# A change to a kernel

A Trainium2 kernel in raw Bass. Each change is traced through the code before it is run; then its result is given, and at the end why.

## The inputs

From the reference program:

~~~python
D_MODEL = 1024
BATCH = 1
SEQ = 256
DEPTH = 2
CHUNK = 64
Q_BLOCK = 128
HEAD_DIM = 64
N_HEADS_FOX = 6
N_HEADS_SB = 5
N_HEADS_DSA = 5
W_FOX = N_HEADS_FOX * HEAD_DIM
W_SB = N_HEADS_SB * HEAD_DIM
W_DSA = N_HEADS_DSA * HEAD_DIM
KV_LATENT = 128
N_IDX_HEADS = 4
IDX_DIM = 64
TOPK_MAX = 256
ROPE_THETA = 500000.0
ROPE_DIM = HEAD_DIM // 4
D_FF = 2816
N_BRANCH = 3
EPS = 1e-6
D_IN = 3 * W_FOX + N_HEADS_FOX + 3 * W_SB + W_DSA + KV_LATENT + N_IDX_HEADS * IDX_DIM + IDX_DIM + N_IDX_HEADS + N_BRANCH * D_MODEL
SWA_Q_HEADS = 8
SWA_KV_HEADS = 2
SWA_WINDOW = 128
MOBA_HEADS = 8
MOBA_BLOCK = 256
MOBA_TOPK = 3
MOBA_Q_CHUNK = 32
D_FF_2 = 4 * D_MODEL
ROPE_THETA_2 = 10000.0
NORM_EPS = 1e-6
NEG_INF = -1e30
SWA_Q_W = SWA_Q_HEADS * HEAD_DIM
SWA_KV_W = SWA_KV_HEADS * HEAD_DIM
MOBA_W = MOBA_HEADS * HEAD_DIM
IN_SPLITS = [SWA_Q_W, SWA_KV_W, SWA_KV_W, MOBA_W, MOBA_W, MOBA_W, D_MODEL, D_MODEL]
IN_W = int(sum(IN_SPLITS))
_drawn_inputs = setup_inputs
def setup_inputs(seed=0):
    out = dict(first_inputs(seed))
    for name, value in second_inputs(seed + 1).items():
        if name != "x":
            out[name + "_2"] = value
    return out
def setup_inputs(seed=0):
    import zlib
    import numpy as np
    out = dict(_drawn_inputs(seed))
    spreads = {}
    factors = {'g_kv_latent': 7.096,
     'g_idx_k': 3.031,
     'g_ffn2': 4.048,
     'g_final': 2.805,
     'rms_mix_2': 8.0,
     'q_norm_swa_2': 8.0,
     'k_norm_swa_2': 8.0,
     'q_norm_moba_2': 8.0,
     'k_norm_moba_2': 8.0,
     'swa_sinks_2': 8.0}
    for name, (base, spread) in spreads.items():
        noise = np.random.default_rng([zlib.crc32(name.encode()), seed]).standard_normal(out[name].shape)
        drawn = base * np.exp(spread * noise) if base else spread * noise
        out[name] = __import__('jax').numpy.asarray(drawn.astype(out[name].dtype))
    for name, factor in factors.items():
        out[name] = (out[name] * factor).astype(out[name].dtype)
    return out
~~~

## The kernel

This version passes the check below. Parts that the changes do not touch are left out, as marked.

~~~python
from contextlib import ExitStack
import numpy as np
import concourse.bass as bass
from concourse import mybir
ALU = mybir.AluOpType
ACT = mybir.ActivationFunctionType
AX = mybir.AxisListType
F32 = mybir.dt.float32
F32R = mybir.dt.float32r
I32 = mybir.dt.int32
P = 128
SEQ, D, LAYERS = 256, 1024, 2
NT = SEQ // P
KD = D // P
HD = 64
EPS = 1e-6
SCALE = HD ** -0.5
MASKED = -1e30
PICKED = -3e38
TOPK = min(256, SEQ // 4)
CHUNK = 64
WINDOW = 128
FF1 = 2816 // P
FOX, SB, DSA, IDX = 6, 5, 5, 4
ROPE1 = 8
BRANCH1, BRANCH2 = 3, 2
YT1 = 9
FF2 = 4096 // P
SWA, MOBA = 8, 8
ROPE2 = 32
W_IN2 = 2304
YT2 = 8
TA, TB = 16, 8
PROJ1 = [(16, 8)] * 8
GATE1 = [(16, 8)] * 8
UP1 = [(16, 8)] * 3
OUT = [(16, 8), (16, 8), (16, 0)]
PROJ2 = [(16, 8)] * 6
GATE2 = [(16, 8)] * 5 + [(8, 0)]
UP2 = [(16, 8), (16, 8), (16, 0)]
SLOTS1 = [(16, 8)] * FF1 + PROJ1 + GATE1 + UP1 + OUT + [(16, 8)] * FF1
# ... lines 42 to 47 stand in the diff
P2_G, P2_BADA, P2_QK, P2_SINK, P2_END = 0, 16, 64, 320, 328
ADA, MOD = 384, 6 * KD
ADA_CHUNKS = 6 * D // ADA // 2
C_ID, C_CAUSAL, C_STRICT, C_CHUNK, C_BAND, C_U, C_ROPE, C_INVF, C_END = (
    0, 128, 512, 896, 1280, 1664, 1920, 1952, 1984)
TWO_PI = (6.28125, 0.0019350051879882812, 3.0199159819567e-07)
def parts_before(slots, kind, n):
    return sum(1 for s in slots[:n] if s[kind])
class LayerSems:
    def __init__(self, sem, parity):
        def one(name):
            return sem(f"{name}_{parity}")
        self.ada_half = [one("ada_half_0"), one("ada_half_1")]
        self.hi_ready = [one("high_a_ready"), one("high_b_ready")]
        self.used = [one("used_a"), one("used_b")]
        self.group_done = one("group_done")
        self.low_copied = one("low_products_copied")
        self.up_added = one("up_sums_added")
        self.act_ready = one("act_ready")
        self.gated_ready = one("gated_ready")
        self.x_ready = one("x_ready")
        self.guess_ready = one("guess_ready")
        self.scale_ready = one("scale_ready")
        self.ms_ready = one("ms_ready")
        self.squares_ready = one("squares_ready")
        self.turned = one("turned")
        self.hhi_ready = one("hhi_ready")
        self.hlo_ready = one("hlo_ready")
        self.proj_copied = one("proj_copied")
        self.scores_ready = one("scores_ready")
        self.scores_taken = one("scores_taken")
        self.max_ready = one("max_ready")
        self.probs_ready = one("probs_ready")
# ... lines 81 to 84 left out
        self.pt_copied = one("pt_copied")
# ... lines 86 to 115 left out
class Walk:
    def __init__(self, slots, n0, count, group, groups_before):
        self.tiles = [(n, kind, i, i == slots[n][kind] - 1)
                      for n in range(n0, n0 + count) for kind in (0, 1) for i in range(slots[n][kind])]
# ... lines 120 to 122 left out
        for e in range(group - 1, len(self.tiles), group):
            n, kind, _, end = self.tiles[e]
# ... lines 125 to 130 left out
class Count:
# ... lines 132 to 139 left out
    def behind(self):
# ... lines 141 to 144 left out
def feed_forward_steps(eng, tiles, step, chain=None):
# ... lines 146 to 148 left out
    before = chain.n if chain else 0
# ... lines 150 to 155 left out
    if chain:
        assert chain.n - before == per, (chain.n - before, per)
        chain.loop = None
        chain.n = before + per * turns
# ... lines 160 to 183 left out
    kind, h = items[tick]
    return kind in HEADS + ("idx",) and h % 2 == 0 and tick + 1 < len(items) and items[tick + 1] == (kind, h + 1)
# ... lines 186 to 190 left out
def build(nc, a):
    with ExitStack() as ctx:
# ... lines 193 to 282 left out
        ident = consts[:, C_ID:C_ID + P]
# ... lines 284 to 286 left out
        ps = ctx.enter_context(nc.psum_tensor("psum", [P, 8, 512], F32))
# ... lines 288 to 302 left out
        def now():
            return sets[layer_at[0] % 2]
# ... lines 305 to 321 left out
        def _(sp):
# ... lines 323 to 331 left out
            for blk in (1, 2):
                slots = SL[blk]
                for l in range(LAYERS):
                    n0 = 0
                    for name, count in segments[blk]:
                        def load(j, p, n0=n0, name=name):
                            static = isinstance(j, int)
                            for kind in (0, 1):
# ... lines 340 to 342 left out
                                if not static:
                                    before = parts_before(slots, kind, n0) + j - 1
                                else:
                                    before = parts_before(slots, kind, n0 + j - 1) if n0 + j else -1
                                sp.wait_ge(lo_ready[kind], l * parts_before(slots, kind, len(slots))
                                           + before + (lo_before(blk, kind) + 2))
                                src = a[f"w{blk}_{name}_{'ab'[kind]}"]
                                sp.dma_start(raw[kind][:, p, 0:tiles * P],
                                             src[l, j, :, 0:tiles * P]).then_inc(land[kind][p], 16)
                        if name.startswith("ffn"):
# ... lines 353 to 356 left out
                            with sp.Fori(0, count // 2 - 1) as i:
                                for u in range(2):
                                    load(i * 2 + 2 + u, (n0 + u) % 2)
                        else:
                            for j in range(count):
                                load(j, (n0 + j) % 2)
                        n0 += count
# ... lines 364 to 371 left out
        def _(pool):
# ... lines 373 to 414 left out
        def turn_list(blk, order):
            return [[(i, source(blk, i), 64 if (blk, i) == (1, 6) else P) for i in pair] for pair in order]
# ... lines 417 to 434 left out
        PREP = ("ckv", "kv", "turn", "idx")
        G_AT = {1: Walk(SLOTS1, FF1 + 8, 8, KD, Walk(SLOTS1, FF1 + 4, 4, KD, 4).groups_after).groups_after,
                2: Walk(SLOTS2, 6, 6, KD, 6).groups_after}
        @block.tensor
        def _(pe):
            state = {}
            def mm3(out, l_hi, l_lo, r_hi, r_lo, start, stop):
                pe.matmul(out, l_hi, r_hi, start=start, stop=False, skip_group_check=True)
                pe.matmul(out, l_hi, r_lo, start=False, stop=False, skip_group_check=True)
                return pe.matmul(out, l_lo, r_hi, start=False, stop=stop, skip_group_check=True)
            def wait_part(l, blk, kind, n):
                slots = SL[blk]
                count = n if not isinstance(n, int) else parts_before(slots, kind, n + 1) - 1
                pe.wait_ge(lo_ready[kind], l * parts_before(slots, kind, len(slots))
                           + lo_before(blk, kind) + count + 3)
            def wait_ffn_part(l, blk, kind, n0, j):
                slots = SL[blk]
                pe.wait_ge(lo_ready[kind], l * parts_before(slots, kind, len(slots))
                           + lo_before(blk, kind) + parts_before(slots, kind, n0) + j + 3)
            def ada_rows(l, n0):
                sems = now()
                added, value = sems.x_ready, 2 * NT * l + 1
                if n0:
                    added, value = last_layer_sems().x_ready, 1
                def columns():
                    pe.wait_ge(sems.ada_lo_ready, 1 if n0 == 0 else 2)
                    pe.wait_ge(added, value)
                    for i in range(ADA_CHUNKS * ADA // P):
                        c = slice(i * P, (i + 1) * P)
                        pe.matmul(ps[:, 4, SEQ + 2 * i:SEQ + 2 * i + 2], ada_hi[:, c], ones_r[:, :], start=True, stop=False,
                                  skip_group_check=True)
                        m = pe.matmul(ps[:, 4, SEQ + 2 * i:SEQ + 2 * i + 2], ada_lo[:, c], ones_r[:, :], start=False, stop=True,
                                      skip_group_check=True)
                    m.then_inc(sems.ada_used, 1)
# ... lines 469 to 478 stand in the diff
                        m = pe.transpose(ps[:, k, t * P:(t + 1) * P], xn[:, t, k * P:(k + 1) * P], ident)
                        if t == NT - 1:
                            m.then_inc(now().turned, 1)
                state["h_waited"] = 0
                state["ada_copied"] = ada[1] if ada else None
            def need_h(k):
                if state["h_waited"] < k + 1:
                    state["h_waited"] = k + 1
                    pe.wait_ge(now().hlo_ready, KD * (state["norms"] - 1) + k + 1)
            def need_ada_bank():
                if state["ada_copied"]:
                    state["ada_copied"]()
                    state["ada_copied"] = None
            def feed_forward(l, blk, n0, tiles, gates, extra={}):
                state.setdefault("gated", 0)
                g0 = state["gated"]
                def gate_up(j, p):
                    if isinstance(j, int) and j == 1:
                        need_ada_bank()
                    wait_ffn_part(l, blk, 0, n0, j)
                    for m in range(gates):
                        for k in range(KD):
                            if isinstance(j, int) and j == 0:
                                need_h(k)
                            c = (m * KD + k) * P
                            bank = gates * p + m
                            if isinstance(j, int) and j == tiles - 1:
                                last_mm = mm3(ps[:, bank, 0:SEQ], whi[0][:, p, c:c + P], wlo[0][:, p, c:c + P],
                                              hhi[:, k, :], hlo[:, k, :], k == 0, k == KD - 1)
                                continue
                            pe.matmul(ps[:, bank, :], whi[0][:, p, c:c + P],
                                      hboth[:, k, :, :].rearrange("p a b -> p (a b)"),
                                      start=k == 0, stop=False, skip_group_check=True)
                            last_mm = pe.matmul(ps[:, bank, SEQ:2 * SEQ], wlo[0][:, p, c:c + P], hhi[:, k, :],
                                                start=False, stop=k == KD - 1, skip_group_check=True)
                    last_mm.then_inc(now().used[0], 1)
                def down(j, p, first_tile, last_tile):
                    wait_ffn_part(l, blk, 1, n0, j)
                    pe.wait_ge(now().gated_ready, g0 + j + 1)
                    for t in range(NT):
                        for h in range(2):
                            last_mm = mm3(ps[:, 4 + 2 * t + h, :], ghi[:, p, t * P:(t + 1) * P],
                                          glo[:, p, t * P:(t + 1) * P],
                                          whi[1][:, p, h * 512:(h + 1) * 512], wlo[1][:, p, h * 512:(h + 1) * 512],
                                          first_tile, last_tile)
                            if last_tile and (t, h) != (NT - 1, 1):
                                last_mm.then_inc(now().sums_ready, 1)
                    last_mm.then_inc(now().used[1], 1)
                def step(j, p, turn):
                    gate_up(j, p)
                    if not (isinstance(j, int) and j == 0):
                        down(j - 1, 1 - p, isinstance(j, int) and j == 1, False)
                    if turn is None and j in extra:
                        extra[j]()
                feed_forward_steps(pe, tiles, step)
                await_next_layer(pe, n0)
                down(tiles - 1, (tiles - 1) % 2, False, True)
                state["gated"] += tiles
            def enter(l, blk, tile):
# ... lines 538 to 545 left out
            def weight(tile):
                n, kind, i, _ = tile
                return whi[kind][:, n % 2, i * P:(i + 1) * P], wlo[kind][:, n % 2, i * P:(i + 1) * P]
            def gate_tile(l, blk, walk, g):
                if g >= 2:
                    pe.wait_ge(now().gate_copied, g - 1)
                for k in range(KD):
                    tile = walk.tiles[g * KD + k]
                    enter(l, blk, tile)
                    hi, lo = weight(tile)
                    m = mm3(ps[:, g % 2, 0:SEQ], hi, lo, hhi[:, k, :], hlo[:, k, :], k == 0, k == KD - 1)
                    finish(m, k == KD - 1, tile)
            def project_turned(l, blk, walk, count, copied_before):
                for g in range(count):
                    bank = (g + copied_before) % ROW_BANKS
                    pe.wait_ge(now().proj_copied, g + copied_before + 1 - ROW_BANKS)
                    for k in range(KD):
                        n, kind, _, _ = walk.tiles[g * KD + k]
                        need_h(k)
                        cols = (2, 1)[kind]
                        m_in = (g % 3) if kind == 0 else 0
                        if k == 0 and m_in == 0:
                            wait_part(l, blk, kind, n)
                        c = (k * cols + m_in) * P
                        m = mm3(ps[:, bank, 0:SEQ], whi[kind][:, n % 2, c:c + P], wlo[kind][:, n % 2, c:c + P],
                                hhi[:, k, :], hlo[:, k, :], k == 0, k == KD - 1)
                    if kind == 1 or m_in == 1:
                        m.then_inc(now().used[kind], 1)
                    else:
                        m.then_inc(now().group_done, 1)
            def project_rows(l, blk, n0, pairs, pairs_before):
                for pair in range(pairs_before, pairs_before + pairs):
                    for kind in (0, 1):
# ... lines 579 to 584 stand in the diff
                                if half == 0 and g == 4:
                                    need_ada_bank()
                                if half == 0 and g >= ROW_BANKS:
                                    pe.wait_ge(now().proj_copied, g + 1 - ROW_BANKS)
                                for i in range(KD // 2):
                                    k = half * (KD // 2) + i
                                    need_h(k)
                                    m = mm3(ps[:, g % ROW_BANKS, 0:w], hhi[:, k, t * P:(t + 1) * P],
                                            hlo[:, k, t * P:(t + 1) * P], whi[kind][:, n % 2, i * w:(i + 1) * w],
                                            wlo[kind][:, n % 2, i * w:(i + 1) * w], k == 0, k == KD - 1)
                                if t == NT - 1:
                                    m.then_inc(now().used[kind], 1)
                                elif half:
                                    m.then_inc(now().group_done, 1)
            def bank_free(items, tick):
                back = tick - 2
                if back >= 0:
                    kind = READ_BY[items[back][0]]
                    s = now().scores_taken if kind == "scores_taken" else now().prep_copied
                    pe.wait_ge(s, count_upto(items, back, lambda k: READ_BY[k] == kind))
                    if items[back][0] == "ckv":
                        pe.wait_ge(now().forget_rows_ready, 2)
            def score_operands(item):
                kind, h = item
                q, k_ = {"fox": lambda: (qk1[:, 0, h // 2, :], qk1[:, 1, h // 2, :]),
                         "sb": lambda: (qk1[:, 2, h // 2, :], qk1[:, 3, h // 2, :]),
                         "idx": lambda: (tt1[:, h // 2, :], tt1[:, 2, :]),
                         "dsa": lambda: (tt1[:, 4 + h // 2, :], tt1[:, 3, :]),
                         "swa": lambda: (tt2[:, h // 2, :], tt2[:, 4 + h // 4, :]),
                         "moba": lambda: (tt2[:, 6 + h // 2, :], tt2[:, 10 + h // 2, :])}[kind]()
                pb = HD * (h % 2)
                return q[pb:pb + HD, :], k_[pb:pb + HD, :]
            def forget_operands(item):
# ... lines 618 to 620 left out
            def scores(blk, items, ticks_):
                with_forget = items[ticks_[0]][0] == "fox"
                last = {}
                for tick in ticks_:
                    q, k_ = score_operands(items[tick])
                    pe.matmul(ps[:, SCORE_BANKS[tick % 2], 0:P], q[:, 0:P], k_[:, 0:P], start=True,
                              stop=not with_forget, skip_group_check=True)
                if with_forget:
                    for tick in ticks_:
                        pick_h, rows = forget_operands(items[tick])
                        pe.matmul(ps[:, SCORE_BANKS[tick % 2], 0:P], pick_h, rows[:, 0:P],
                                  start=False, stop=True, skip_group_check=True)
                for tick in ticks_:
                    q, k_ = score_operands(items[tick])
                    last[tick] = pe.matmul(ps[:, SCORE_BANKS[tick % 2], P:3 * P], q[:, P:SEQ], k_[:, 0:SEQ], start=True,
                                           stop=not with_forget, skip_group_check=True)
                if with_forget:
                    for tick in ticks_:
                        pick_h, rows = forget_operands(items[tick])
                        last[tick] = pe.matmul(ps[:, SCORE_BANKS[tick % 2], P:3 * P], pick_h, rows[:, 0:SEQ],
                                               start=False, stop=True, skip_group_check=True)
# ... lines 642 to 646 left out
            def item_scores(blk, items, tick):
# ... lines 648 to 653 left out
                need = TOKENS[blk].get(items[tick])
                if need:
                    pe.wait_ge(now().tokens_ready, need)
                if kind in ("kv", "idx", "dsa", "swa", "moba"):
                    before = max(i for i in range(tick) if items[i] and items[i][0] in PREP and items[i][0] != "idx")
                    pe.wait_ge(now().prep_copied, count_upto(items, before, lambda k: k in PREP))
# ... lines 660 to 664 left out
                bank = SCORE_BANKS[tick % 2]
                m = None
                if kind == "ckv":
                    for t in range(NT):
                        pe.transpose(ps[:, bank, t * P:(t + 1) * P], tok1[:, t, 3, 0:P], ident)
                    f = [fcol[:, t, :, :].rearrange("p a b -> p (a b)") for t in range(NT)]
                    pe.matmul(ps[:, bank, SEQ:2 * SEQ], f[0], consts[:, C_U:C_U + SEQ], start=True, stop=False,
                              skip_group_check=True)
                    m = pe.matmul(ps[:, bank, SEQ + P:2 * SEQ], f[1], consts[:, C_U:C_U + P], start=False, stop=True,
                                  skip_group_check=True)
                elif kind == "kv":
                    for t in range(NT):
                        m = pe.matmul(ps[:, bank, t * P:(t + 1) * P], kvt[:, t * P:(t + 1) * P],
                                      pr()[:, P1_WKV:P1_WKV + P], start=True, stop=True, skip_group_check=True)
                elif kind == "turn":
                    for i, src, w in TURNS[blk][h]:
                        for t in range(NT):
                            m = pe.transpose(ps[0:w, bank, (i % 2) * SEQ + t * P:(i % 2) * SEQ + (t + 1) * P],
                                             src(t), ident)
                m.then_inc(now().prep_ready, 1)
            def item_turn(blk, items, tick):
                if tick < 0 or tick >= len(items) or not items[tick] or items[tick][0] not in HEADS:
                    return
                e = count_upto(items, tick, lambda k: k in HEADS)
                pe.wait_ge(now().probs_ready, e)
                if e > 2:
                    pe.wait_ge(now().pt_copied, e - 2)
                s = (sm if blk == 1 else sm2)
                for b in range(3):
                    m = pe.transpose(ps[:, 4 + e % 2, b * P:(b + 1) * P], s[:, tick % 3, b * P:(b + 1) * P], ident)
                m.then_inc(now().pt_ready, 1)
            def item_values(blk, items, tick):
                if tick < 0 or tick >= len(items) or not items[tick] or items[tick][0] not in HEADS:
# ... lines 698 to 706 stand in the diff
                    if kind == "fox":
                        return tok1[:, t, 0, h * HD:(h + 1) * HD]
                    if kind == "sb":
                        return tok1[:, t, 1, h * HD:(h + 1) * HD]
                    if kind == "dsa":
                        return kvv[:, t, HD:2 * HD]
                    if kind == "swa":
                        return tok2[:, t, 640 + (h // 4) * HD:640 + (h // 4 + 1) * HD]
                    return tok2[:, t, 1792 + h * HD:1792 + (h + 1) * HD]
                pe.matmul(ps[:, bank, 0:HD], q[:, 0:P], v(0), start=True, stop=True, skip_group_check=True)
                pe.matmul(ps[:, bank, HD:2 * HD], q[:, P:2 * P], v(0), start=True, stop=False, skip_group_check=True)
                pe.matmul(ps[:, bank, HD:2 * HD], q[:, 2 * P:3 * P], v(1), start=False, stop=True,
                          skip_group_check=True).then_inc(now().pv_ready, 1)
            def ticks(l, blk, items, gates, walk):
                pe.wait_ge(now().proj_copied, 20 if blk == 1 else 12)
                if blk == 2:
                    pe.wait_ge(now().gain_copied, 2)
                for tick in range(len(items) + 3):
                    g = gate_of(blk, tick)
                    if g is not None:
                        gate_tile(l, blk, walk, g)
                    if tick < len(items) and items[tick]:
                        item_scores(blk, items, tick)
                    item_turn(blk, items, tick - 2)
                    item_values(blk, items, tick - 3)
            def turn_y(blk, tiles, heads):
                pe.wait_ge(now().y_done, heads)
                pe.wait_ge(now().gate_copied, 24 if blk == 1 else 16)
                y = y1 if blk == 1 else y2
                for i in range(tiles):
                    b = (i // 2) % 4
                    if i % 2 == 0 and i // 2 >= 4:
                        pe.wait_ge(now().ylo_ready, i // 2 - 3)
                    for t in range(NT):
                        m = pe.transpose(ps[:, b, (i % 2) * SEQ + t * P:(i % 2) * SEQ + (t + 1) * P],
                                         y[:, t, i * P:(i + 1) * P], ident)
# ... lines 743 to 748 stand in the diff
                        pe.wait_ge(now().up_taken, f - 3)
                    per = tiles // branches
                    for i in range(tiles):
                        tile = up_walk.tiles[f * tiles + i]
                        enter(l, blk, tile)
                        hi, lo = weight(tile)
                        br = i // per
                        bank = UP_BANKS[f % 4] + br // 2
                        m = mm3(ps[:, bank, (br % 2) * SEQ:(br % 2 + 1) * SEQ], hi, lo, yhi[:, i, :], ylo[:, i, :],
                                i % per == 0, i % per == per - 1)
                        finish(m, i == tiles - 1, tile)
                pe.wait_ge(now().up_taken, KD - 2)
                kt_ = 0
                for n in range(out_n0, out_n0 + 3):
                    for kind in (0, 1):
                        rows = SL[blk][n][kind] // KD
                        if rows:
                            wait_part(l, blk, kind, n)
                        if not rows:
                            continue
                        last_part = kt_ + rows == KD
                        if last_part:
                            pe.wait_ge(now().merged_ready, KD)
                        order = [(r, t, h) for r in range(rows) for t in range(NT) for h in range(2)]
                        if last_part:
                            order = [(r, t, h) for t in range(NT) for h in range(2) for r in range(rows)]
                        for r, t, h in order:
                            k = kt_ + r
                            if (t, h) == (0, 0) and not last_part:
                                pe.wait_ge(now().merged_ready, k + 1)
                            c = r * D + h * 512
                            m = mm3(ps[:, 4 + 2 * t + h, :], hhi[:, k, t * P:(t + 1) * P],
                                    hlo[:, k, t * P:(t + 1) * P], whi[kind][:, n % 2, c:c + 512],
                                    wlo[kind][:, n % 2, c:c + 512], k == 0, k == KD - 1)
                            if last_part and r == rows - 1 and (t, h) != (NT - 1, 1):
                                m.then_inc(now().sums_ready, 1)
                        kt_ += rows
                        m.then_inc(now().used[kind], 1)
            def spread_gain(bank, count):
                pe.wait_ge(now().diag_ready, count)
                pe.matmul(ps[:, bank, :], ones, diag[:, :, :].rearrange("p a b -> p (a b)"),
                          start=True, stop=True, skip_group_check=True).then_inc(now().spread, 1)
            pe.wait_ge(ident_in, 16)
            ada = None
            for blk in (1, 2):
                for l in range(LAYERS):
                    enter_layer(LAYERS * (blk - 1) + l)
                    state.clear()
                    if blk == 1:
                        norm(ada)
                        feed_forward(l, 1, 0, FF1, 2)
                        norm(ada_rows(l, 0))
                        pe.wait_ge(consts_in, 16)
                        project_rows(l, 1, FF1, 2, 0)
                        project_turned(l, 1, Walk(SLOTS1, FF1 + 4, 4, KD, 4), 12, 8)
                        pe.wait_ge(params_in[layer_at[0] % 2], 16 * (layer_at[0] // 2 + 1))
# ... lines 805 to 815 stand in the diff
                        project_rows(l, 2, 4, 1, 2)
                        spread_gain(7, 2)
# ... lines 818 to 824 stand in the diff
            enter_layer(0)
            chain = Count(act, now().act_chain)
            state = {}
            def seen(s, name, k=1):
                state[name] = state.get(name, 0) + k
                act.wait_ge(s, state[name])
            def split_high(l, blk, kind, n, p=None, j=None, n0=None):
                slots = SL[blk]
                if j is None:
                    if n >= len(slots) or not slots[n][kind]:
                        return
                    p, width = n % 2, slots[n][kind] * P
                    seq = sum(1 for i in range(n) if i % 2 == p and slots[i][kind])
                    reuse = parts_before(slots, kind, n - 1) if n >= 2 else 0
                else:
                    width = slots[n0][kind] * P
                    seq = sum(1 for i in range(n0) if i % 2 == 0 and slots[i][kind]) if p == 0 else \
                        sum(1 for i in range(n0) if i % 2 == 1 and slots[i][kind])
                    seq = seq + j[1]
                    reuse = parts_before(slots, kind, n0) + j[0] - 1
                if j is None and n < 2 and layer_at[0]:
                    last = SL[1 if layer_at[0] <= LAYERS else 2]
                    act.wait_ge(last_layer_sems().used[kind], parts_before(last, kind, len(last) - 1 + n))
                act.wait_ge(land[kind][p], l * (16 * per_layer(blk, kind, p)) + seq * 16
                            + (16 * landed_before(blk, kind, p) + 16))
                if not isinstance(reuse, int) or reuse > 0:
                    act.wait_ge(now().used[kind], reuse)
                act.activation(whi[kind][:, p, 0:width], raw[kind][:, p, 0:width], ACT.Copy).then_inc(now().hi_ready[kind], 1)
            def row_guesses(first=False):
                def square(t, h):
                    if not first:
                        seen(now().x_ready, "x")
                    c = slice(h * 512, (h + 1) * 512)
# ... lines 858 to 870 left out
            def norm(cols, shifts=None, between=None, after=None, first=False):
                row_guesses(first)
                if between:
                    between()
                for k in range(KD):
                    seen(now().turned, "turned")
                    act.activation(hhi[:, k, :], ps[:, k, 0:SEQ], ACT.Identity, scale=cols(k),
                                   bias=0.0 if shifts is None else shifts(k)).then_inc(now().hhi_ready, 1)
                if after:
                    after()
# ... lines 881 to 884 left out
            def feed_forward(l, blk, n0, tiles, gates, extra={}):
                e0 = tiles - 1 if blk == 1 and n0 else 0
                def step(j, p, i):
# ... lines 888 to 891 left out
                    if not closing:
                        act.activation(up_low[:, p, 0:gates, :], ps[:, gates * p:gates * (p + 1), SEQ:2 * SEQ],
                                       ACT.Copy).then_inc(now().low_copied, 1)
                    elif gates == 2:
# ... lines 896 to 898 left out
                    if gates == 2 and not closing:
# ... lines 900 to 917 left out
                if gates == 2:
                    act.preload_act_table_set("exp_and_others")
                feed_forward_steps(act, tiles, step)
                if gates == 2:
# ... lines 922 to 940 left out
            def project_rows(l, blk, n0, pairs, pairs_before, during={}):
                for pair in range(pairs_before, pairs_before + pairs):
                    n = n0 + 2 * (pair - pairs_before)
                    split_high(l, blk, 1, n + 1)
                    split_high(l, blk, 0, n + 2)
                    for kind in (0, 1):
                        w = (512, 256)[kind]
                        for t in range(NT):
                            g = 4 * pair + 2 * kind + t
                            if t == NT - 1:
                                mark = ("ab"[kind], parts_before(SL[blk], kind, n + 2))
                            else:
                                mark = ("g", 2 * pair + kind + 1)
                            if blk == 1:
                                out = tok1[:, t, 2 - 2 * pair:4 - 2 * pair, :].rearrange("p a b -> p (a b)")
                                out = out[:, kind * 512:kind * 512 + w]
                            else:
                                c = pair * 768 + kind * 512
                                out = tok2[:, t, c:c + w]
                            copy_projection(mark, out, ps[:, g % ROW_BANKS, 0:w], 1.0)
                        if kind == 0:
                            split_high(l, blk, 0, n + 3)
                            split_high(l, blk, 1, n + 2)
                            if pair in during:
                                during[pair]()
            def item_softmax(blk, items, tick):
                kind, h = items[tick]
                s = (sm if blk == 1 else sm2)[:, tick % 3, :]
                bank = SCORE_BANKS[tick % 2]
# ... lines 970 to 984 left out
            def item_early(blk, items, tick):
                kind, h = items[tick]
                bank = SCORE_BANKS[tick % 2]
# ... lines 988 to 992 left out
                elif kind in ("ckv", "kv", "turn", "idx"):
                    e = count_upto(items, tick, lambda k: k in ("ckv", "kv", "turn", "idx"))
                    act.wait_ge(now().prep_ready, e)
                    if kind == "ckv":
                        chain.also(act.activation(frow[:, :], ps[:, bank, SEQ:2 * SEQ], ACT.Copy))
                        act.activation(kvt[:, :], ps[:, bank, 0:SEQ], ACT.Identity,
                                       scale=pr()[:, P1_GKV:P1_GKV + 1]).then_inc(now().prep_copied, 1)
                    elif kind == "kv":
                        act.activation(kvv[:, :, :].rearrange("p t c -> p (t c)"), ps[:, bank, 0:SEQ],
                                       ACT.Copy).then_inc(now().prep_copied, 1)
                    elif kind == "idx":
                        if h >= 3:
                            act.wait_ge(now().index_added, h - 2)
                        act.activation(sm[:, tick % 3, :], ps[:, bank, 0:384], ACT.Relu).then_inc(now().prep_copied, 1)
                    else:
                        todo = TURNS[blk][h]
                        for q, (i, _, w) in enumerate(todo):
                            dst, scale = TURNED[blk](i)
                            m = act.activation(dst[0:w, :], ps[0:w, bank, (i % 2) * SEQ:(i % 2 + 1) * SEQ], ACT.Copy,
# ... lines 1012 to 1015 left out
            def item_copy(blk, items, tick):
# ... lines 1017 to 1020 left out
                act.activation((pts if blk == 1 else pts2)[:, e % 2, :], ps[:, 4 + e % 2, 0:384],
                               ACT.Copy).then_inc(now().pt_copied, 1)
# ... lines 1023 to 1032 left out
            def ticks(l, blk, items, gates, walk, n0):
                for tick in range(len(items) + 3):
# ... lines 1035 to 1041 left out
                    if g is not None:
                        gate_tile(blk, walk, g)
                        if g % 3 == 1 and g < gates - 2:
# ... lines 1045 to 1097 left out
            def gain_row(bank, h):
                seen(now().spread, "spread")
                act.activation(gtb[:, h * 512:(h + 1) * 512], ps[:, bank, :], ACT.Copy).then_inc(now().gain_copied, 1)
# ... lines 1101 to 1104 left out
            for blk in (1, 2):
                for l in range(LAYERS):
# ... lines 1107 to 1111 left out
                    if blk == 1:
                        act.wait_ge(params_in[layer_at[0] % 2], 16 * (layer_at[0] // 2 + 1))
                        norm(lambda k: pr()[:, P1_G + k:P1_G + k + 1], first=l == 0, **starts)
                        feed_forward(l, 1, 0, FF1, 2)
                        norm(lambda k: pr()[:, P1_G + 8 + k:P1_G + 9 + k])
# ... lines 1117 to 1122 left out
                        norm(lambda k: pr()[:, P1_G + 16 + k:P1_G + 17 + k], after=lambda: split_high(l, 1, 0, FF1 + 23))
                        feed_forward(l, 1, FF1 + 22, FF1, 2)
                    else:
# ... lines 1126 to 1129 left out
                        norm(lambda k: ncol[:, k:k + 1], lambda k: mod[:, k:k + 1], **starts)
# ... lines 1131 to 1138 left out
                        norm(lambda k: ncol[:, KD + k:KD + k + 1], lambda k: mod[:, 24 + k:25 + k],
# ... lines 1140 to 1142 left out
        def _(dve):
# ... lines 1144 to 1146 left out
            def seen(s, name, k=1):
                state[name] = state.get(name, 0) + k
                dve.wait_ge(s, state[name])
            def split_low(l, blk, kind, n, p=None, j=None, n0=None):
                slots = SL[blk]
                if j is None:
                    if n >= len(slots) or not slots[n][kind]:
                        return
                    p, width, count = n % 2, slots[n][kind] * P, parts_before(slots, kind, n + 1)
                else:
                    width, count = slots[n0][kind] * P, j + (parts_before(slots, kind, n0) + 1)
                dve.wait_ge(now().hi_ready[kind], count)
# ... lines 1159 to 1185 left out
            def norm(cols, shifts=None, between=None, after=None):
                for t in range(NT):
                    row_factor(t)
                    dve.tensor_scalar(xn[:, t, :], x[:, t, :], rstd[:, t:t + 1], None,
                                      ALU.mult).then_inc(now().scale_ready, 1)
                if between:
                    between()
                for k in range(KD):
                    seen(now().hhi_ready, "hhi")
                    high = hhi[:, k, :].bitcast(F32)
                    if shifts is None:
                        m = dve.scalar_tensor_tensor(hlo[:, k, :], ps[:, k, 0:SEQ], cols(k), high, ALU.mult, ALU.subtract)
                    else:
                        tmp = (fd, fq)[k % 2]
                        chain(dve.tensor_scalar(tmp[:, :], ps[:, k, 0:SEQ], cols(k), shifts(k), ALU.mult, ALU.add))
                        m = dve.tensor_tensor(hlo[:, k, :], tmp[:, :], high, ALU.subtract)
                    m.then_inc(now().hlo_ready, 1)
                if after:
                    after()
            def feed_forward(l, blk, n0, tiles, gates, extra={}):
                e0 = state.get("ffn", 0)
                s0 = tiles - 1 if e0 else 0
                chain.per = 12 if gates == 2 else 6
                f = 0 if n0 == 0 else 1
                def step(j, p, turn):
                    gated = fa if gates == 2 or p == 0 else fq
                    closing = turn is None and j == tiles - 1
                    if gates == 2:
                        c = f * ADA_CHUNKS + (0 if turn is None else turn + 1)
                        with_ada = turn is not None or j in (1, 2)
                        half = 1 - p
                        if with_ada:
                            dve.wait_ge(ada_in[half], l * (32 * ADA_CHUNKS) + c * 16 + 16)
                            if half:
                                dve.wait_ge(now().ada_half[0], c + 1)
                        def ada_part(k):
# ... lines 1222 to 1224 left out
                            w, cs = ada_w[:, half, k, :], csilu[:, half * 4 + k:half * 4 + k + 1]
                            if half == 0 and k == 0:
# ... lines 1227 to 1229 left out
                            if k < 3:
                                chain.also(m)
                                if k:
                                    chain.behind()
                            else:
                                m.then_inc(now().ada_half[half], 1)
                        wait = chain.behind if with_ada else (lambda: dve.wait_ge(now().dve_chain, chain.value()))
# ... lines 1237 to 1251 left out
                        if with_ada:
                            chain.behind()
# ... lines 1254 to 1257 left out
                        if with_ada:
                            chain.behind()
# ... lines 1260 to 1320 left out
            def gain_diagonals(g0, h):
# ... lines 1322 to 1324 left out
                dve.tensor_tensor(diag[:, :, :], ident.unsqueeze(1).broadcast_to([P, 4, P]),
                                  cols.unsqueeze(2).broadcast_to([P, 4, P]), ALU.mult).then_inc(now().diag_ready, 1)
            def row_splits(l, blk, n0, pair):
                n = n0 + 2 * pair
# ... lines 1329 to 1347 left out
            def item_early(blk, items, tick):
                kind, h = items[tick]
                s = (sm if blk == 1 else sm2)[:, tick % 3, :]
                bank = SCORE_BANKS[tick % 2]
                if kind in HEADS:
# ... lines 1353 to 1359 left out
                    if kind == "sb":
                        dve.tensor_tensor(s, ps[:, bank, 0:384], m, ALU.add).then_inc(now().scores_taken, 1)
# ... lines 1362 to 1364 left out
                    chain.also(dve.tensor_tensor_reduce(s[:, 0:P], ps[:, bank, 0:P], m[:, 0:P], 1.0, PICKED,
                                                        ALU.add, ALU.max, rowmax[:, tick, 0:1]))
                    dve.tensor_tensor_reduce(s[:, P:3 * P], ps[:, bank, P:3 * P], m[:, P:3 * P], 1.0, PICKED,
# ... lines 1368 to 1376 left out
                elif kind == "ckv":
                    dve.wait_ge(now().prep_copied, 1)
                    for r in (slice(32, 64), slice(96, P)):
                        dve.tensor_tensor(frow[r, :], ps[r, bank, SEQ:2 * SEQ], frow[r, :].bitcast(F32),
# ... lines 1381 to 1422 left out
            def ticks(l, blk, items, gates, n0):
                for tick in range(len(items) + 4):
                    g, before = gate_of(blk, tick), gate_of(blk, tick - 1)
# ... lines 1426 to 1431 left out
                    if before is not None and before % 3 == 1 and before < gates - 2:
                        split_low(l, blk, 0, n0 + before // 3 + 2)
# ... lines 1434 to 1464 left out
            def tokens1_forget():
# ... lines 1466 to 1473 left out
                chain(dve.tensor_reduce(folded_id[:, :], ident.rearrange("p (a b) -> p b a", b=32), AX.X, ALU.add))
# ... lines 1475 to 1495 left out
            def top_rounds(t, rounds):
                c = slice(0, P) if t == 0 else slice(P, 3 * P)
                for _ in range(rounds):
# ... lines 1499 to 1562 left out
            def merge(l, blk, walk, n0, branches, gt):
# ... lines 1564 to 1573 left out
                for f in range(KD):
# ... lines 1575 to 1579 left out
                    bank = UP_BANKS[f % 4]
# ... lines 1581 to 1584 left out
                    dve.scalar_tensor_tensor(
                        mt[:, 0:branches, :].rearrange("p a b -> p (a b)"),
                        g[:, f * branches:(f + 1) * branches, :].rearrange("p a b -> p (a b)"), 1.0,
                        ps[:, bank:bank + 2, :].rearrange("p a b -> p (a b)")[:, 0:branches * SEQ],
# ... lines 1589 to 1652 left out
            for blk in (1, 2):
                for l in range(LAYERS):
# ... lines 1655 to 1657 left out
                    def first_splits(ada=pending_ada):
                        if ada:
                            keep_ada(*ada)
# ... lines 1661 to 1664 left out
                    if blk == 1:
                        g = lambda k: pr()[:, P1_G + k:P1_G + k + 1]
                        norm(g, **starts)
                        feed_forward(l, 1, 0, FF1, 2)
                        norm(lambda k: g(8 + k), after=lambda: (keep_ada(l, 0, now()), split_low(l, 1, 1, FF1),
# ... lines 1670 to 1677 left out
                        norm(lambda k: g(16 + k), after=lambda: split_low(l, 1, 0, FF1 + 23))
                        feed_forward(l, 1, FF1 + 22, FF1, 2)
                        pending_ada = (l, 1, now())
                    else:
# ... lines 1682 to 1685 left out
                        norm(lambda k: ncol[:, k:k + 1], lambda k: mod[:, k:k + 1], **starts)
# ... lines 1687 to 1691 left out
                        norm(lambda k: ncol[:, KD + k:KD + k + 1], lambda k: mod[:, 24 + k:25 + k],
# ... lines 1693 to 1695 left out
def lay_out(inputs):
# ... lines 1697 to 1704 left out
    def parts(name, stream, count):
        n_l = stream.shape[0]
        full = np.zeros((n_l, count * 24, P, P), stream.dtype)
        full[:, :stream.shape[1]] = stream
        full = full.reshape(n_l, count, 24, P, P).transpose(0, 1, 3, 2, 4)
        a[name + "_a"] = full[:, :, :, :16].reshape(n_l, count, P, 16 * P)
        a[name + "_b"] = full[:, :, :, 16:].reshape(n_l, count, P, 8 * P)
# ... lines 1712 to 1716 left out
        both = np.concatenate([t[:, :FF1], t[:, FF1:]], axis=2)
# ... lines 1718 to 1723 left out
    for key, n in (("qa", 384), ("ka", 384), ("va", 384), ("fa", FOX), ("qb", 320), ("kb", 320), ("vb", 320),
                   ("qc", 320), ("ckv", 128), ("qi", 256), ("ki", 64), ("wi", IDX), ("gates", 3 * D)):
# ... lines 1726 to 1741 left out
    g = as_tiles(cut["gates"]).reshape(LAYERS, 3, KD, KD, P, P).transpose(0, 2, 1, 3, 4, 5)
# ... lines 1743 to 1810 left out
~~~

## The check

Each version is built for the chip and then run in the instruction-level simulator with its race detector on. The run must end, and the outputs must be finite and agree with the reference within bounds. A version can fail by a data race, a semaphore race, a deadlock, NaN or inf, wrong values, a read of memory that it has not written, or a refusal by the build. The simulator fills memory that was never written with NaN and refuses most reads of bytes that still belong to an earlier tile. The race detector takes semaphore waits and drains, with what follows from them, as order. Queue order serves between TensorE's matmuls and transposes, except in the row-tile case below; on another engine it does not order a compute instruction's write after an earlier compute instruction's read, whatever the distance. It also counts as data races, when nothing orders them, two engines on one PSUM bank and 32-partition quadrant, reads included; two matmuls from different row tiles of one tiling mode into one bank and quadrant; and two Pool instructions in which different Q7 cores both read or both write the same 16 partitions, the cores being counted from each operand's start partition. A wait on an engine's compute instruction covers its earlier compute instructions. Most reads of SBUF or PSUM bytes last written under another tensor's name are refused, padding included.

## Change 1, to the kernel above

~~~diff
--- before.py
+++ after.py
@@ -42,6 +42,7 @@
 SLOTS2 = PROJ2 + GATE2 + UP2 + OUT + [(8, 8)] * FF2
 assert len(SLOTS1) % 2 == 0 and len(SLOTS2) % 2 == 0
 UP_BANKS = (4, 6, 0, 2)
+HOLD_VALUES = {1: {1: 10, 5: 12, 7: 4}, 2: {6: 4, 9: 6, 11: 4, 13: 4}}
 ROW_BANKS = 6
 SCORE_BANKS = (2, 3)
 P1_G, P1_GKV, P1_BF, P1_GIDX, P1_WKV, P1_END = 0, 24, 25, 31, 95, 223
@@ -469,10 +470,14 @@
                 def copied():
                     pe.wait_ge(sems.ada_copied, 1 if n0 == 0 else 2)
                 return columns, copied
-            def norm(ada=None):
+            def hold(bank, count):
+                for _ in range(count):
+                    pe.matmul(ps[:, bank, 3 * P:4 * P], ident, ident, start=True, stop=True, skip_group_check=True)
+            def norm(ada=None, before=0):
                 n = state["norms"] = state.get("norms", 0) + 1
                 if ada:
                     ada[0]()
+                hold(1, before)
                 for t in range(NT):
                     pe.wait_ge(now().scale_ready, NT * (n - 1) + t + 1)
                     for k in range(KD):
@@ -579,6 +584,9 @@
                         w = (512, 256)[kind]
                         for half in range(2):
                             n = n0 + 2 * (pair - pairs_before) + half
+                            if blk == 2 and (pair, kind, half) == (0, 0, 1):
+                                need_h(KD - 1)
+                                hold(2, 10)
                             wait_part(l, blk, kind, n)
                             for t in range(NT):
                                 g = 4 * pair + 2 * kind + t
@@ -698,9 +706,10 @@
                     return
                 kind, h = items[tick]
                 e = count_upto(items, tick, lambda k: k in HEADS)
-                pe.wait_ge(now().pt_copied, e)
                 if e > 2:
                     pe.wait_ge(now().y_done, e - 2)
+                hold(6 + e % 2, HOLD_VALUES[blk].get(e, 0))
+                pe.wait_ge(now().pt_copied, e)
                 q = (pts if blk == 1 else pts2)[:, e % 2, :]
                 bank = 6 + e % 2
                 def v(t):
@@ -743,6 +752,7 @@
                     if i % 2 == 1 or i == tiles - 1:
                         m.then_inc(now().y_turned, 1)
             def up_and_out(l, blk, up_walk, tiles, branches, out_n0):
+                hold(7, 7)
                 pe.wait_ge(now().ylo_ready, (tiles + 1) // 2)
                 for f in range(KD):
                     if f >= 4:
@@ -805,11 +815,11 @@
                         ticks(l, 1, schedule1(), 24, Walk(SLOTS1, FF1 + 8, 8, KD, 0))
                         turn_y(1, YT1, FOX + SB + DSA)
                         up_and_out(l, 1, Walk(SLOTS1, FF1 + 16, 3, YT1, 0), YT1, 3, FF1 + 19)
-                        norm()
+                        norm(before=8)
                         feed_forward(l, 1, FF1 + 22, FF1, 2)
                         ada = ada_rows(l, FF1 + 22)
                     else:
-                        norm(ada)
+                        norm(ada, before=32 if l else 6)
                         ada = None
                         project_rows(l, 2, 0, 2, 0)
                         spread_gain(6, 1)
@@ -818,7 +828,7 @@
                         ticks(l, 2, schedule2(), 16, Walk(SLOTS2, 6, 6, KD, 0))
                         turn_y(2, YT2, SWA + MOBA)
                         up_and_out(l, 2, Walk(SLOTS2, 12, 3, YT2, 0), YT2, 2, 15)
-                        norm()
+                        norm(before=14)
                         feed_forward(l, 2, 18, FF2, 1, {1: lambda: spread_gain(2, 3), 2: lambda: spread_gain(3, 4)})
         @block.scalar
         def _(act):
~~~

### Trace

1. The hunks in order.
 - `HOLD_VALUES` adds a table of counts, keyed by block and head number e.
 - `hold(bank, count)` issues `count` matmuls of `ident` by `ident` into `ps[:, bank, 384:512]` with `start=True, stop=True` and no increment. `norm` gains `before` and calls `hold(1, before)` ahead of the `scale_ready` waits.
 - `project_rows`: in block 2, at (pair, kind, half) = (0, 0, 1), `need_h(7)` then `hold(2, 10)`.
 - `item_values`: the `pt_copied` wait moves behind the `y_done` wait, with a hold on bank 6 or 7 between them.
 - `up_and_out`: `hold(7, 7)` first.
 - `norm` calls: 8 in block 1; 6 (l=0) or 32 (l=1) at the start of a block 2 layer; 14 for its second norm.

2. Is the matmul legal? `ident = consts[:, C_ID:C_ID + P]` is a [128,128] operand on 128 partitions, already used by every transpose. The output is 128 fp32 columns, inside one 2 KiB bank. `pe.wait_ge(ident_in, 16)` stands before the first layer, so the bytes have landed. `hold` is defined before `norm` in the same function, and the later helpers see it. It is legal.

3. What does a hold disturb? The Trainium skill (PSUM page) says a first matmul clears the written-bits of the whole bank in the quadrants it writes. It also says that two engines in one bank and quadrant collide whatever the columns. So each site needs three facts: no open accumulation group in the bank, no live data in columns 384..511, and no ACT or DVE access still outstanding. Write after write on TensorE follows queue order; all holds use the full 128 rows, and the 64-row score matmuls go to banks 2 and 3.

4. `norm(before=8)` in block 1, bank 1. Its last use is in `up_and_out`: `UP_BANKS[f % 4] + br // 2` with f=2 and f=6 gives banks 0 and 1. DVE reads `ps[:, bank:bank + 2, :]`. Is the f=6 read over? The wait `up_taken, KD - 2` is 6, which covers only f=0..5. That leaves the question open at this point. The last output part then runs `pe.wait_ge(now().merged_ready, KD)`, and merging f=6 and f=7 consumes those reads. The output products go to banks 4..7. Their readers do not touch bank 1. The hold therefore follows the f=6 read. The same path serves 14 in block 2, where two branches fill only `bank` itself, so bank 1 is not even written by the up products.

5. Could the norm that is starting use bank 1 on another engine? ACT reads `ps[:, k, 0:SEQ]` only after `turned`, which PE gives after the holds, and DVE follows `hhi_ready`. The destination of the squares is in omitted lines, so nothing is concluded about it from print.

6. Start of block 2, l=0: `norm(ada, before=6)`. The preceding feed-forward has gates=2 and 22 tiles. Tile 21 has p=1, banks 2 and 3; tile 20 has banks 0 and 1. `down(21)` waits `gated_ready, g0 + 22`, so tile 20 has been consumed. `ada[0]()` fills bank 4, columns 256..303 (8*384/128 = 24 pairs), and the hold in bank 1 does not clear its bits. Closed.

7. Start of block 2, l=1: 32 holds after a feed-forward with gates=1. `bank = gates * p + m` gives bank p; tile 31 has p=1, so it uses bank 1 itself. Is its reader still active? `await_next_layer`, then `down(31)`, which waits `gated_ready, g0 + 32`. The gated value of tile 31 is made from bank 1, so its reads precede that increment. Live data: the closing tile wrote only columns 0..255 and has been consumed. The extra gain products use banks 2 and 3, at j=1 and j=2. Closed, by a narrower margin than step 6.

8. `hold(2, 10)` in `project_rows`. Bank 2 last holds the transposes of k=2, read by ACT and DVE. Half 0 calls `need_h(0..3)`. At half 1, `need_h(7)` finds `h_waited` = 4, sets 8 and waits `hlo_ready >= KD*(norms-1)+8`. Every hlo comes after its PSUM read and after `hhi_ready`, so both engines are out of bank 2.
 Can this wait deadlock? hlo 4..7 need only `turned`, all of which precede on PE. DVE and ACT reach their row copies and, apart from slot 0's first split (`between`), their splits after that loop. Half 0's `used` increments, given at t=1, are already issued. Closed.
 Open groups: g=0 and g=1 accumulate across the halves in banks 0 and 1. Bank 2 is first used at g=2 (kind 1). Clearing bits in bank 2 leaves them alone. The second call has `pairs_before` = 2, so pair 0 does not recur. Block 1 is excluded.

9. `item_values`. Both waits still precede the value products, and PE issues only holds between them, which need no other engine. Swapping them therefore forms no new cycle. What did `pt_copied, e` cover that the hold now lacks?
 - Block 1, e=1, bank 7, no `y_done` wait. Previous users: the norm's k=7 transpose, whose readers were covered by `need_h(7)` in the projections. Rows use banks 0..5 (`ROW_BANKS` = 6), turned projections likewise, gates 0 and 1, scores 2 and 3, turned probabilities 4 and 5. Nothing outstanding is shown.
 - Block 1, e=5 and 7: bank 7, with waits `y_done` 3 and 5. The previous value product in bank 7 is e-2. Its readers are exactly what that wait covers.
 - Block 2, e=6: bank 6, `y_done` 4. e=9, 11, 13: bank 7, `y_done` 7, 9, 11. The gain spreads in banks 6 and 7 were closed by `gain_copied, 2` at the start of `ticks`.
 Value products fill only columns 0..127, and those of e follow the hold with their own starts. The open group at `HD:2*HD` begins after the hold. Closed.

10. `hold(7, 7)` in `up_and_out`. It is issued before `ylo_ready`. `turn_y` began with `y_done, heads`: 16 heads in both blocks, so e=15 in bank 7 has been read. `turn_y` itself writes banks 0..3, whose split readers stay there. In block 1 the first up products are f=0 in banks 4 and 5, and f=1 starts fresh groups in 6 and 7; in block 2 they fill only 4 and 6. DVE's merge read of 768 columns from bank 6 ends at column 255 of bank 7, so the held columns are never consumed. Closed.

11. Does any later full-bank read meet identity values? Feed-forward tiles restart with `start=k == 0` over the full bank. The `ckv` and `turn` reads cover columns written for that item. No increment count changes, so no semaphore target shifts.

12. Weighing. Each hold lands in a bank with no open group, no live columns 384..511 and its readers waited for. The riskiest new access is the block 2, l=1 hold in bank 1, right after tile 31 used that bank; `pe.wait_ge(now().gated_ready, g0 + j + 1)` in `down` closes it. Next is the e=1 hold in bank 7, closed by `need_h`. The residue is an omitted ACT or DVE scratch use of bank 1 during the row squares. The forecast is a pass.

Verdict before the run: it passes the check (chance of passing: 90 in 100).

### Result

The version passed the check. It also gave the right result on a Trainium2 chip.

## Why change 1 passed

A near version failed with a data race:

~~~text
PsumBankConflict: PSUM bank conflict (core 0): Activation READ(psum) and the earlier PE WRITE(psum) both use PSUM bank 1, partitions 0-31, and nothing orders them: the earlier instruction is PE instruction #23 and engine Activation is only synchronized with PE instructions through #10.
Prior Instruction I-906 :  PE Matmult out=[dt.float32@psum_set+896:[[4096, 128], [1, 128]]] in=[dt.float32@constants_57_set:[[1984, 128], [1, 128]], dt.float32@constants_57_set:[[1984, 128], [1, 128]]] start_tensor_calc=True stop_tensor_calc=True tile_size=(128, 128) tile_position=(0, 0) 
[cut]
~~~

From that version to this one:

~~~diff
--- before.py
+++ after.py
@@ -474,5 +474,5 @@
                 for _ in range(count):
                     pe.matmul(ps[:, bank, 3 * P:4 * P], ident, ident, start=True, stop=True, skip_group_check=True)
-            def norm(ada=None, before=0, behind=0):
+            def norm(ada=None, before=0):
                 n = state["norms"] = state.get("norms", 0) + 1
                 if ada:
@@ -485,5 +485,4 @@
                         if t == NT - 1:
                             m.then_inc(now().turned, 1)
-                hold(1, behind)
                 state["h_waited"] = 0
                 state["ada_copied"] = ada[1] if ada else None
@@ -506,6 +505,4 @@
                         for k in range(KD):
                             if isinstance(j, int) and j == 0:
-                                if gates == 1 and k:
-                                    hold(1, 1)
                                 need_h(k)
                             c = (m * KD + k) * P
@@ -589,4 +586,5 @@
                             n = n0 + 2 * (pair - pairs_before) + half
                             if blk == 2 and (pair, kind, half) == (0, 0, 1):
+                                need_h(KD - 1)
                                 hold(2, 10)
                             wait_part(l, blk, kind, n)
@@ -808,5 +806,5 @@
                     state.clear()
                     if blk == 1:
-                        norm(ada, behind=0 if l else 8)
+                        norm(ada)
                         feed_forward(l, 1, 0, FF1, 2)
                         norm(ada_rows(l, 0))
@@ -822,5 +820,5 @@
                         ada = ada_rows(l, FF1 + 22)
                     else:
-                        norm(ada, before=32 if l else 6, behind=6)
+                        norm(ada, before=32 if l else 6)
                         ada = None
                         project_rows(l, 2, 0, 2, 0)
~~~

The place most easily broken is a hold in a norm bank. In `norm`, `hold(1, before)` is issued before the transposes, so ACT's read of `ps[:, k, 0:SEQ]` for k=1, gated by `turned`, follows both transpose and holds. DVE follows through `hhi_ready`.

The near version also had `hold(1, behind)` after the transposes, with `norm(ada, behind=0 if l else 8)`. The k=1 transpose of t=1 is the 8+2 = 10th and already gives `turned`, so ACT may read bank 1 while later PE writes are in flight. The message fits: Activation is synchronized with PE through #10, and the write is #23, among the holds at 17 to 24. Its output, offset 896 = 512 + 384, is bank 1, column 384, with constants as both inputs. The reader is likely the `hhi` activation. The block 2 `behind=6` and the `hold(1, 1)` ahead of `need_h(k)` have the same shape (not run).

The deciding rule, in the message and the Trainium skill's PSUM page, is bank and quadrant whatever the columns. Earlier readers of bank 1 are covered by `gated_ready` in `down` and by `merged_ready, KD`.

The trace in hindsight. The forecast was right. Step 5 decided it: `turned`, "which PE gives after the holds", is the order that the near version lost. Recounted: 24 ada pairs in columns 256..303, tile 31 in bank 1, `y_done` 3 and 5, then 4, 7, 9, 11, and 768 columns ending at column 255 of bank 7. Steps 4, 7 and 9 rest partly on left-out lines that give `merged_ready`, `gated_ready` and `y_done`. The pass settles their doubts for the simulator, with step 5's about the destination of the squares. In step 8 `need_h(3)` in half 0 already covers bank 2's readers of k=2, so `need_h(KD - 1)` is not what protects that hold.

To carry over. When filler matmuls are added to a PSUM bank, check whether they come before or after the increment that releases that bank's readers; unused columns give no protection, since conflicts go by bank and quadrant.
